# A change to a kernel

A Trainium2 kernel in Tile. Each change is traced through the code before it is run; then its result is given, and at the end why.

## The inputs

From the reference program:

~~~python
D_MODEL = 1024
BATCH = 1
SEQ = 256
DEPTH = 4
GRID_W = 64
CTX_LEN = 256
N_MIXERS = 3
D_FF = 4 * D_MODEL
RMS_EPS = 1e-6
ROPE_BASE = 10000.0
Q_BLOCK = 128
FOURIER_GROUPS = 4
DIFF_HEADS = D_MODEL // 128
DIFF_HEAD_DIM = D_MODEL // (2 * DIFF_HEADS)
DIFF_V_DIM = 2 * DIFF_HEAD_DIM
MLA_HEADS = 16
MLA_NOPE_DIM = 64
MLA_ROPE_DIM = 32
MLA_V_DIM = 64
MLA_Q_RANK = 256
MLA_KV_RANK = 128
MLA_DOWN = MLA_Q_RANK + MLA_KV_RANK + MLA_ROPE_DIM
N_FOURIER = (DEPTH + 2) // 3
N_DIFF = (DEPTH + 1) // 3
N_MLA = DEPTH // 3
DEPTH_2 = 1
N_META = 16
MIX_WIDTH = D_MODEL
POOL_WIDTH = MIX_WIDTH // 2
POOL_WINDOWS = (2, 4, 8, 16)
N_POOL_GROUPS = 4
POOL_GROUP = POOL_WIDTH // N_POOL_GROUPS
GLA_HEADS = 4
GLA_VDIM = MIX_WIDTH - POOL_WIDTH
GLA_HEAD_V = GLA_VDIM // GLA_HEADS
GLA_KDIM = GLA_VDIM // 2
GLA_HEAD_K = GLA_KDIM // GLA_HEADS
GATE_RANK = 16
GATE_NORMALIZER = 16.0
CHUNK = 64
N_GROUPS = 4
EXPERTS_PER_GROUP = 4
N_EXPERTS = N_GROUPS * EXPERTS_PER_GROUP
EPS = 1e-6
def setup_inputs(seed=0):
    out = dict(first_inputs(seed))
    for name, value in second_inputs(seed + 1).items():
        if name != "x":
            out[name + "_2"] = value
    return out
def setup_inputs(seed=0):
    import zlib
    import numpy as np
    out = dict(_drawn_inputs(seed))
    spreads = {}
    factors = {'diff_lambda_q1': 7.6,
     'diff_subln_g': 3.131,
     'mla_q_norm_g': 8.0,
     'mla_kv_norm_g': 8.0,
     'b_router_group_2': 21.829,
     'b_router_expert_2': 4.819}
    for name, (base, spread) in spreads.items():
        noise = np.random.default_rng([zlib.crc32(name.encode()), seed]).standard_normal(out[name].shape)
        drawn = base * np.exp(spread * noise) if base else spread * noise
        out[name] = __import__('jax').numpy.asarray(drawn.astype(out[name].dtype))
    for name, factor in factors.items():
        out[name] = (out[name] * factor).astype(out[name].dtype)
    return out
~~~

## The kernel

This version passes the check below. Parts that the changes do not touch are left out, as marked.

~~~python
import math
from collections import deque
from contextlib import ExitStack
from itertools import chain
import numpy as np
import concourse.bass as bass
import concourse.tile as tile
from concourse import mybir
from concourse.masks import make_identity
F32 = mybir.dt.float32
F32R = mybir.dt.float32r
I32 = mybir.dt.int32
# ... lines 13 to 16 left out
P = 128
D = 1024
NT = D // P
LAT = 256
TOK = 512
FF = 4096
EPS = 1e-6
UC = 1024
BANKS = {"a": 3, "b": 2, "w": 3}
HL_BUFS = 5
RAW_BUFS = 4
META = 16
# ... lines 29 to 35 left out
def _rows(w, kt):
    n = w.shape[1]
    return w.reshape(kt, P, n).transpose(1, 0, 2).reshape(P, kt * n)
# ... lines 39 to 107 left out
def second_units(u, mt):
# ... lines 109 to 114 left out
    for c in (0, 512):
        for q in range(4):
            u.append((UC, lambda i, c=c, q=q: _rows(i["w_out_2"][0][q * 256:(q + 1) * 256, c:c + 512], 2)))
    for e in range(16):
        for q in range(4):
            u.append((UC, lambda i, e=e, q=q: _rows(np.concatenate(
# ... lines 121 to 134 left out
def _tables():
# ... lines 136 to 140 left out
    s0 = sin[:, :P].copy()
    s0[:, 0] = 0
    c2 = np.concatenate([cos[:, :P], s0, nyq, np.zeros((256, P - 1))], axis=1)
    t["dft_ch"] = _rows(c2, 2).astype(np.float32)
    t["dft_seq"] = _rows(np.concatenate([cos, sin], axis=1), 2).astype(np.float32)
    t["dft_half"] = _rows(np.concatenate([cos[:, :P + 1], np.zeros((256, 1)), s0], axis=1), 2).astype(np.float32)
# ... lines 147 to 151 left out
    t["rope_diff"] = np.concatenate([np.tile(c, (2, 1)), np.tile(s, (2, 1))], axis=1)
    c, s = _rope(4, 32)
    t["rope_mla"] = np.concatenate([s, c, c, s])
    start = np.ones((P, SEQ2), np.float32)
    start[:, [0] + [e + 1 for e in CHUNK_ENDS[:-1]]] = 0
    t["chunk_start"] = start
    i = np.arange(P)
    causal = (i[:, None] <= i[None, :]) & (i[:, None] // 64 == i[None, :] // 64)
    t["iota"] = np.tile(np.arange(1, P + 1, dtype=np.float32)[None], (P, 1))
    t["upto"] = (i[:, None] <= i[None, :]).astype(np.float32)
    t["causal"] = causal.astype(np.int32)
    return t
# ... lines 164 to 170 stand in the diff
    a["g_mix"] = _cols(i["norm_mix_g"])
    a["g_mlp"] = _cols(i["norm_mlp_g"])
    a["g_last"] = _cols(np.stack([i["final_g"], i["norm_mix_w_2"][0]]))
    a["four_b"] = _cols(i["fourier_b"])
    lam = np.stack([i["diff_lambda_q1"][0], i["diff_lambda_q2"][0],
                    i["diff_lambda_k1"][0], i["diff_lambda_k2"][0]])
    a["lam"] = np.broadcast_to(lam[None], (P, 4, 64))
    a["subln"] = i["diff_subln_g"][0][:, None]
    a["g_q"] = _cols(i["mla_q_norm_g"][0])
    a["g_kv"] = _cols(i["mla_kv_norm_g"][0])
    a["meta"] = _rows(i["meta_tokens_2"].T, 8)
    a["gate_up"] = i["w_gate_up_2"][0]
# ... lines 183 to 188 left out
    a["router"] = _rows(np.concatenate([i["w_router_group_2"][0], i["w_router_expert_2"][0]], axis=1), 8)
    a["g_out"] = np.broadcast_to(i["final_norm_w_2"][None], (P, D))
    a["route_b"] = np.broadcast_to(rb[None], (P, 20))
    units = _weight_units(stages)
# ... lines 193 to 199 left out
class Weights:
    def __init__(s, b, widths):
# ... lines 202 to 204 left out
        s.raw, s.hl = {}, {}
# ... lines 206 to 209 left out
    def load(s):
        while s.loaded < len(s.widths) and s.loaded < s.done + RAW_BUFS + len(s.more):
            u = s.loaded
            k = (u - s.start) % (RAW_BUFS + len(s.more)) - RAW_BUFS
            if k < 0:
                s.raw[u] = s.b.fix.tile([P, UC], F32, name=f"raw{u}", tag="raw", bufs=RAW_BUFS)
            else:
                s.raw[u] = s.more[k]
            w = s.widths[u]
            step = 512 if s.more and u == s.start else w
            for c in range(0, w, step):
                s.b.nc.sync.dma_start(s.raw[u][:, c:c + step], s.b.a["ws"][bass.ds(s.rows[u], P), c:c + step])
            s.loaded += 1
    def piece(s):
# ... lines 224 to 226 left out
        if s.part == 0:
            s.hl[u] = tuple(s.b.fix.tile([P, UC], F32R, name=f"{n}{u}", tag=n, bufs=HL_BUFS)
# ... lines 229 to 232 left out
        hi, lo = s.hl[u]
        s.b.split(s.raw[u][:, c], hi[:, c], lo[:, c])
        s.part += 1
        if s.part * step >= w:
            s.part = 0
            s.done += 1
            del s.raw[u]
            s.load()
        return True
    def tick(s, n=3):
        for _ in range(n):
            if not s.piece():
                break
    def take(s):
# ... lines 247 to 250 left out
        return s.hl[u]
    def free(s, n=1):
        for _ in range(n):
            del s.hl[s.freed]
            s.freed += 1
class Builder:
    def __init__(s, ctx, tc, a, out, stages, dump):
        s.ctx, s.tc, s.nc, s.a, s.out, s.dump = ctx, tc, tc.nc, a, out, dump
        nc = s.nc
        s.fix = ctx.enter_context(tc.tile_pool(name="fix", bufs=1))
        s.ps = ctx.enter_context(tc.tile_pool(name="ps", bufs=1, space=PSUM))
        s.stages = stages
        s.cond = s.const("cond", [P, 8, 2])
        widths = [c for c, _ in _weight_units(stages)]
        s.w = Weights(s, widths[:len(widths) - EXPERT_UNITS] if 4 in stages else widths)
# ... lines 266 to 272 stand in the diff
        s.ident = s.fix.tile([P, P], F32, name="ident")
        make_identity(nc, s.ident)
        s.ones = s.fix.tile([P, 32], F32, name="ones")
        nc.vector.memset(s.ones, 1.0)
        t = s.fix.tile([P, TOK], F32, name="thirty", tag="tmp", bufs=4)
        nc.vector.memset(t, 1.0 / 32)
        s.thirty_r = s.fix.tile([P, P], F32R, name="thirty_r")
        nc.vector.tensor_copy(s.thirty_r, t[:, :P])
        s.eps = s.fix.tile([P, 1], F32, name="eps")
        nc.vector.memset(s.eps, EPS)
        s.hhi = s.fix.tile([P, NT, TOK + 2], F32R, name="hhi")
        s.hlo = s.fix.tile([P, NT, TOK + 2], F32R, name="hlo")
        s.scale, s.behind = None, []
# ... lines 286 to 291 left out
        s.modt, s.amod = {}, {}
        s.acc = {}
    def const(s, name, shape, pool=None, dt=F32):
        t = (pool or s.fix).tile(shape, dt, name=f"c_{name}")
        v = t
        if len(shape) == 3:
            v = t.rearrange("p a b -> p (a b)")
        src = s.a[name]
        if len(src.shape) == 3:
            src = src.rearrange("p a b -> p (a b)")
        s.nc.sync.dma_start(v, src)
        return t
    def bank(s, name, tag):
        return s.ps.tile([P, TOK], F32, name=name, tag=tag, bufs=BANKS[tag])
    def split(s, src, hi, lo):
        s.nc.scalar.copy(hi, src)
        return s.nc.vector.tensor_sub(lo, src, hi.bitcast(F32))
    def mm(s, out, terms, start=True, stop=True):
        n = len(terms)
        for i, (lh, ll, rh, rl) in enumerate(terms):
            f, l = start and i == 0, stop and i == n - 1
            s.nc.tensor.matmul(out, lh, rh, start=f, stop=False)
            s.nc.tensor.matmul(out, ll, rh, start=False, stop=False)
            last = s.nc.tensor.matmul(out, lh, rl, start=False, stop=l)
        return last
    def streams(s, n):
        return [(r, slice(r * LAT, (r + 1) * LAT)) for r in range(n // LAT)]
    def sq_acc(s, src, q=0):
        n = src.shape[-1]
        k, acc, last = s.acc.get(q, (0, None, None))
        tag, bufs = ("acc", 2) if k == 0 else ("sq", 3)
        new = s.fix.tile([P, SEQ2], F32, name="sq", tag=tag, bufs=bufs)[:, :n]
        s.nc.scalar.activation(new, src, AF.Square)
        if k == 0:
            acc = new
        elif k < NT - 1:
            s.added = s.nc.vector.tensor_add(acc, acc, new).ins
        else:
            last = new
        s.acc[q] = (k + 1, acc, last)
        if s.scale is not None:
            hi, lo, a = s.hhi[:, k, LAT:TOK], s.hlo[:, k, LAT:TOK], s.scale[:, k, 0:1]
            s.nc.scalar.activation(hi, src, AF.Copy, scale=a)
            s.behind.append((lo, src, a, hi.bitcast(F32)))
            if k < 5 or k > 5:
                with ExitStack() as ctx:
                    if k > 5:
                        ctx.enter_context(s.tc.issue_after(s.added))
                    for v in s.behind:
                        s.nc.vector.scalar_tensor_tensor(*v, op0=ALU.mult, op1=ALU.subtract)
                s.behind = []
    def col_rsqrt(s, accs, n, ch, name, tag="b"):
# ... lines 344 to 350 left out
        rs = s.fix.tile([P, 4], F32, name=f"rs_{name}", tag="rs", bufs=4)
# ... lines 352 to 356 left out
    def row_rsqrt(s, accs, n, ch, name, tag="b"):
        rs = s.col_rsqrt(accs, n, ch, name, tag)
# ... lines 359 to 364 left out
    def rsqrt(s, out, src, scale, eps=None):
        nc, (p, w) = s.nc, src.shape
        v = s.fix.tile([P, 16], F32, name="rsv", tag="rsv", bufs=4)[:p, :w]
        q = s.fix.tile([P, 16], F32, name="rsq", tag="rsq", bufs=4)[:p, :w]
        if eps is None:
            root = nc.scalar.activation(q, src, AF.Sqrt, bias=s.eps[:p], scale=scale)
            nc.vector.tensor_scalar(v, src, scale, EPS, op0=ALU.mult, op1=ALU.add)
        else:
            nc.vector.scalar_tensor_tensor(v, src, scale, eps, op0=ALU.mult, op1=ALU.add)
# ... lines 374 to 377 left out
        return root.ins, nc.vector.scalar_tensor_tensor(out, v, 1.5, q, op0=ALU.add, op1=ALU.mult).ins
    def rstd(s, n, name, q=0):
        _, acc, last = s.acc.pop(q)
        return s.row_rsqrt([acc, last], n, D, name)
    def norm_h(s, q, a, b, name):
# ... lines 383 to 385 left out
        for ct in range(NT):
            u = s.fix.tile([P, LAT], F32, name="u", tag="u", bufs=3)
            hi, lo = s.hhi[:, ct, c], s.hlo[:, ct, c]
            nc.vector.scalar_tensor_tensor(u, s.x[:, ct, c], a[:, ct, q:q + 1], r[:, :LAT], op0=ALU.mult, op1=ALU.mult)
            nc.scalar.activation(hi, u, AF.Identity, bias=b[:, ct, q:q + 1])
            nc.vector.scalar_tensor_tensor(lo, u, b[:, ct, q:q + 1], hi.bitcast(F32), op0=ALU.add, op1=ALU.subtract)
    def norm_mix(s, l):
        return lambda q: s.norm_h(q, s.amod[l][:, 0], s.modt[l][:, 0:8], f"mix{l}")
    def norm_mlp(s, l):
        return lambda q: s.norm_h(q, s.amod[l][:, 1], s.modt[l][:, 24:32], f"mlp{l}")
    def late_mix(s, l):
        b = s.fix.tile([P, NT, 2], F32, name="fb32", tag="fb32")
        s.fb = tuple(s.fix.tile([P, NT, 2], F32R, name=f"fb{q}", tag=f"fb{q}") for q in range(2))
        s.nc.vector.memset(b, 0.0)
        s.nc.vector.tensor_scalar(b[:, :, 0], s.modt[l][:, 0:8, 0], 16.0, None, op0=ALU.mult)
        s.split(b, *s.fb)
        s.scale = s.amod[l][:, 0]
        def after(q):
            _, acc, last = s.acc.pop(q)
            s.scale, s.late = None, s.col_rsqrt([acc, last], LAT, D, f"mix{l}{q}")
        return after
    def late_norm(s, l):
        b = s.modt[l][:, 24:32, 0:1].to_broadcast([P, NT, 2])
        s.split(b, s.hhi[:, :, TOK:], s.hlo[:, :, TOK:])
        s.scale = s.amod[l][:, 1]
        def after(q):
            s.scale, s.late = None, s.rstd(LAT, f"mlp{l}{q}", q)
        return after
    def mod_steps(s, l, pool, parts=((0, 1), (2, 3), (4, 5)), bufs=4):
        nc = s.nc
        raws, order = deque(), deque((c, kt) for part in parts for kt in range(NT) for c in part)
        def load():
            if order:
                c, kt = order.popleft()
                raws.append(pool.tile([P, UC], F32, name=f"mw{l}_{c}{kt}", tag="mraw", bufs=bufs))
                s.mod_dma = nc.sync.dma_start(raws[-1], s.a["mod_w"][l, kt * P:(kt + 1) * P, c * UC:(c + 1) * UC])
        s.mod_tiles(l)
        for _ in range(bufs):
            load()
        for part in parts:
            m = len(part)
            n = m * LAT
            ps = s.bank(f"mod{l}_{part[0]}", "a")
            for kt in range(NT):
                ws = [raws.popleft() for _ in part]
                for j in range(4):
                    nc.tensor.matmul(ps[32 * j:32 * j + 32, :n], s.csilu[:, 2 * kt:2 * kt + 32], ws[j * m // 4][:, j * n % UC:j * n % UC + n],
# ... lines 433 to 439 stand in the diff
            s.mod_rows(l, part[0], m, sb)
            yield
    def mod_tiles(s, l):
        if l not in s.modt:
            s.modt[l] = s.fix.tile([P, 48, 2], F32, name=f"modt{l}", tag="modt", bufs=3)
            s.amod[l] = s.fix.tile([P, 2, NT, 2], F32, name=f"amod{l}", tag="amod", bufs=3)
    def mod_rows(s, l, c, m, sb):
        nc = s.nc
        tp = s.bank(f"modtp{l}_{c}", "b")
        for q in range(2 * m):
            nc.tensor.transpose(tp[:, q * P:(q + 1) * P], sb[:, q * P:(q + 1) * P], s.ident)
        v = tp[:, :m * LAT].rearrange("p (q j x) -> p j q x", q=2 * m, j=4)
        ct = slice(8 * c, 8 * c + 8 * m)
        nc.vector.tensor_add(s.modt[l][:, ct].rearrange("p (j q) x -> p j q x", j=4), v[:, :, :, 0:2],
                             s.mod_b[:, l, ct].rearrange("p (j q) -> p j q", j=4).unsqueeze(3).to_broadcast([P, 4, 2 * m, 2]))
        for k, g in ((1, s.g_mix), (4, s.g_mlp)):
            if c <= k < c + m:
                nc.vector.scalar_tensor_tensor(s.amod[l][:, k // 4], s.modt[l][:, 8 * k:8 * k + 8], 1.0,
                                               g[:, l, :].unsqueeze(2).to_broadcast([P, NT, 2]), op0=ALU.add, op1=ALU.mult)
    def mod_sums(s, l, pool, cs=(0, 1, 2), bufs=4):
        nc = s.nc
        raws, order = deque(), deque((c, kt, z) for c in cs for kt in range(NT) for z in range(2))
        def load():
            if order:
                c, kt, z = order.popleft()
                raws.append(pool.tile([P, UC], F32, name=f"mw{l}_{c}{kt}{z}", tag="mraw", bufs=bufs))
                c0 = c * 2048 + z * UC
                nc.sync.dma_start(raws[-1], s.a["mod_w"][l, kt * P:(kt + 1) * P, c0:c0 + UC])
        s.mod_tiles(l)
        for _ in range(bufs):
            load()
        for c in cs:
            streams = range(2 if l == 1 or (l == 2 and c == 0) else 1)
            acc = [pool.tile([P, 2048], F32, name=f"macc{l}_{c}{r}", tag=f"macc{r}", bufs=1) for r in streams]
            for kt in range(NT):
                for z in range(2):
                    w = raws.popleft()
                    for r in streams:
                        a, k = acc[r][:, z * UC:(z + 1) * UC], s.csilu[:, 2 * kt + r:2 * kt + r + 1]
                        if kt == 0:
                            with s.tc.issue_after(s.anchors[0]):
                                nc.scalar.activation(a, w, AF.Copy, scale=k)
                        else:
                            for h in range(0, UC, MOD_STEP):
                                v = slice(h, h + MOD_STEP)
                                with s.tc.issue_after(s.anchors[1]):
                                    nc.vector.scalar_tensor_tensor(a[:, v], w[:, v], k, a[:, v], op0=ALU.mult, op1=ALU.add)
                    load()
                    yield
# ... lines 489 to 493 left out
            sb = s.fix.tile([P, TOK], F32, name=f"modsb{l}_{c}", tag="tmp", bufs=4)
            nc.scalar.copy(sb, ps)
            yield
            s.mod_rows(l, 2 * c, 2, sb)
            yield
    def residual(s, ct, ps, gates, streams, stats=True):
        for q, c in streams:
            s.nc.vector.scalar_tensor_tensor(s.x[:, ct, c], ps[:, c], gates[:, ct, q:q + 1], s.x[:, ct, c],
                                             op0=ALU.mult, op1=ALU.add)
            if stats:
                s.sq_acc(s.x[:, ct, c], q)
                if stats == "last":
                    s.gain_last(ct)
    def gain_last(s, ct):
        v, hi, lo = s.x[:, ct, LAT:], s.hhi[:, ct, META:SEQ2], s.hlo[:, ct, META:SEQ2]
        s.nc.scalar.activation(v, s.x[:, ct, :LAT], AF.Copy, scale=s.g_last[:, 0, ct:ct + 1])
        s.sq_acc(v, 1)
# ... lines 511 to 517 stand in the diff
            s.mm(ps[:, c], [(u[0][:, k * P:(k + 1) * P], u[1][:, k * P:(k + 1) * P], hi[:, k, c], lo[:, k, c])
                            for k in ks], start=0 in ks, stop=NT - 1 in ks)
        if head:
            us = [s.w.take() for _ in range(head)]
            pss = [s.bank(f"gk{m}", "wwwaa"[m]) for m in range(head)]
            cols = [slice(0, w)] if late or together or n == LAT else [c for _, c in streams]
            for c in cols:
                for k in range(NT):
                    for m in range(head):
                        part(pss[m], us[m], c, [k])
                        if c is cols[-1] and k == NT - 1:
# ... lines 529 to 534 stand in the diff
            u, ps = s.w.take(), s.bank(f"gk{m}", "w")
            part(ps, u, slice(0, w), range(NT))
            s.w.free()
            evac(m, ps, streams)
            s.w.tick()
        if tail:
            us = [s.w.take() for _ in range(tail)]
            for q, c in streams:
                for z, u in enumerate(us):
                    m = mts - tail + z
                    ps = s.bank(f"gk{m}_{q}", ("abb", "www")[q][z] if late else "wa"[q])
                    part(ps, u, c, range(NT))
                    if q == len(streams) - 1:
                        s.w.free()
                    evac(m, ps, [(q, c)])
                    if q == len(streams) - 1:
                        s.w.tick()
                if after:
                    after(q)
        elif after:
            after(0)
    def mlp(s, l, n, filler, after):
        nc = s.nc
        gates = s.modt[l][:, 40:48]
        streams = s.streams(n)
        with s.tc.tile_pool(name=f"mlp{l}", bufs=1) as ph:
            fill = filler(ph)
            hid = {}
            if n == LAT:
                rms = ph.tile([P, LAT], F32, name="rms")
                nc.vector.tensor_copy(rms, s.late[:, :LAT])
                src, w = [v[:, :, LAT:] for v in (s.hhi, s.hlo)], LAT + 2
            else:
                src = w = None
            def up(c):
                hid[c] = tuple(ph.tile([P, 4, n], F32R, name=f"hid{q}_{c}", tag=f"hid{q}", bufs=2)
                               for q in range(2))
                def evac(m, ps, _):
                    r = s.fix.tile([P, TOK], F32, name="relu", tag="tmp", bufs=4)
# ... lines 574 to 580 left out
                    q = s.fix.tile([P, TOK], F32, name="relu2", tag="tmp", bufs=4)
                    nc.scalar.activation(q[:, :n], r[:, :n], AF.Square)
                    s.anchors = nc.scalar.copy(hid[c][0][:, m], q[:, :n]).ins, nc.vector.tensor_sub(
                        hid[c][1][:, m], q[:, :n], hid[c][0][:, m].bitcast(F32)).ins
                    for _ in range(((1, 2, 0, 0)[l]) if c else 2 * (l == 0)):
                        next(fill, None)
                s.gemm_k8(n, evac, mts=4, head=(4 if n == LAT else 3) if c == 0 else 0, src=src, w=w)
            def part(ps, u, m, hl, c):
                s.mm(ps[:, c], [(u[0][:, k * 256 + m * P:][:, :P], u[1][:, k * 256 + m * P:][:, :P],
                                 hl[0][:, k, c], hl[1][:, k, c]) for k in range(4)])
            def down(c):
                hl = hid.pop(c)
                for z in range(4):
                    u = s.w.take()
                    for m in range(2):
                        ps = s.bank(f"dn{c}_{z}{m}", "a")
                        part(ps, u, m, hl, slice(0, n))
                        if m == 1:
                            s.w.free()
                        s.residual(2 * z + m, ps, gates, streams, stats=c == 7 and ("last" if l == 3 else True))
                        s.w.tick(0 if z > 0 and c == 7 and l == 2 else 2)
                    for _ in range((1, 1 + z % 2, 1, 0)[l]):
                        next(fill, None)
            def last_down(c):
                hl = hid.pop(c)
# ... lines 606 to 628 left out
            else:
                if l == 3:
                    s.meta_tokens()
                elif l + 1 in s.stages:
                    after = s.late_mix(l + 1)
# ... lines 634 to 638 left out
    def biased(s, gb, gates):
        def evac(ct, ps, streams):
# ... lines 641 to 646 left out
    def fourier_tables(s, ph):
        m1 = s.const("m1", [P, 3], ph)
        fb = s.const("four_b", [P, 2, NT], ph)
        tabs = []
        for name, w, u in (("dft_ch", 384, 258), ("dft_seq", 512, 512)):
            raw = ph.tile([P, 1024], F32, name=f"raw_{name}", tag="rawtab", bufs=1)
            s.nc.sync.dma_start(raw[:, :2 * w], s.a[name])
            tabs.append([ph.tile([P, 2, u], F32R, name=f"{name}{q}") for q in range(2)])
            s.split(raw[:, :2 * w].rearrange("p (k c) -> p k c", k=2)[:, :, :u], *tabs[-1])
        s.tables = m1, fb, *tabs
    def fourier(s, l, n, fill):
        nc, j = s.nc, l // 3
        modt = s.modt[l]
        with s.tc.tile_pool(name=f"four{l}", bufs=1) as ph:
            m1, fb, (chh, chl), (sqh, sql) = s.tables
            gb = ph.tile([P, NT, 2], F32, name="gb")
# ... lines 663 to 666 left out
            def stage1(g):
                hi = ph.tile([P, nt, 258], F32R, name=f"abh{g}", tag="abh", bufs=2)
                lo = ph.tile([P, nt, 258], F32R, name=f"abl{g}", tag="abl", bufs=2)
                ab[g] = (hi, lo)
                for t in range(nt):
                    ps = s.bank(f"s1_{g}{t}", "aaab"[(2 * g + t) % 4])
                    c, r = slice(LAT + t * P, LAT + (t + 1) * P), s.late[:, t:t + 1]
                    s.mm(ps[:, :258], [(s.hhi[:, 2 * g + k, c], s.hlo[:, 2 * g + k, c], chh[:, k], chl[:, k])
                                       for k in range(2)])
                    s.anchors = nc.scalar.activation(hi[:, t], ps[:, :258], AF.Copy, scale=r).ins, \
                        nc.vector.scalar_tensor_tensor(lo[:, t], ps[:, :258], r, hi[:, t].bitcast(F32),
                                                       op0=ALU.mult, op1=ALU.subtract).ins
                    next(fill, None)
            def stage2(g):
                hi, lo = ab.pop(g)
                pp, pq = s.bank(f"p{g}", "w"), s.bank(f"q{g}", "w")
                def shift(ps, f):
                    s.mm(ps, [(chh[:, k, f], chl[:, k, f], s.fb[0][:, 2 * g + k], s.fb[1][:, 2 * g + k])
                              for k in range(2)], start=False, stop=False)
                main = [(hi[:, t, 0:P], lo[:, t, 0:P], sqh[:, t, 0:256], sql[:, t, 0:256]) for t in range(2)]
                s.mm(pp[:, :n], main[:1], stop=False)
                shift(pp[:, 0:2], slice(0, P))
                s.mm(pp[:, :n], main[1:], start=False)
                main = [(hi[:, t, P:256], lo[:, t, P:256], sqh[:, t, 256:512], sql[:, t, 256:512]) for t in range(2)]
                s.mm(pq[:, :n], main[:1], stop=False)
                s.mm(pq[0:1, :n], [(hi[:, t, 256:257], lo[:, t, 256:257], sqh[:, t, 0:256], sql[:, t, 0:256])
                                   for t in range(2)], start=False, stop=False)
                shift(pq[0:1, 0:2], slice(256, 257))
                s.mm(pq[:, :n], main[1:], start=False)
                sp = ph.tile([P, n], F32, name="sp", tag="sp", bufs=1)
                sq = ph.tile([P, n], F32, name="sq2", tag="sq2", bufs=1)
                nc.scalar.copy(sp, pp[:, :n])
                nc.scalar.copy(sq, pq[:, :n])
                for k, (src, sc, other) in enumerate(((sq, 1, pp), (sp, 0, pq))):
                    f = s.fix.tile([P, TOK], F32, name="f", tag="tmp", bufs=4)
                    nc.vector.scalar_tensor_tensor(f[:, :n], src, m1[:, sc:sc + 1], other[:, :n],
                                                   op0=ALU.mult, op1=ALU.add)
                    s.split(f[:, :n], fhi[:, 2 * g + k], flo[:, 2 * g + k])
            stage1(0)
            for g in range(4):
                if g + 1 < 4:
                    stage1(g + 1)
                stage2(g)
                with s.tc.issue_after(s.anchors[0]), s.tc.issue_after(s.anchors[1]):
                    s.w.tick()
            for _ in fill:
                pass
            nc.vector.tensor_mul(gb, modt[:, 16:24, :], fb[:, j, :].unsqueeze(2).to_broadcast([P, NT, 2]))
            s.gemm_k8(n, s.biased(gb, modt[:, 16:24]), src=(fhi, flo), after=s.late_norm(l))
    def fourier_first(s):
        nc = s.nc
# ... lines 718 to 792 stand in the diff
                cosr = [[Fm[z][:, 2 * g + k, :, 0:H + 1] for z in range(2)] for k in range(2)]
                s.mm(vp, [(ch[0][:, k, 0:P], ch[1][:, k, 0:P], *cosr[k]) for k in range(2)])
                for k in range(2):
                    for z in range(2):
                        nc.tensor.matmul(vq, ch[0][:, k, 2 * P:3 * P], cosr[k][z], start=k + z == 0, stop=False)
                last = s.mm(vq[:, :, 0:P], [(ch[0][:, k, P:2 * P], ch[1][:, k, P:2 * P], Fm[0][:, 2 * g + k, :, H + 1:],
# ... lines 799 to 805 stand in the diff
                nc.scalar.copy(rp[:, :, 0:P - 1], vp[:, :, P - 1:0:-1])
                nc.scalar.activation(rsp[:, :, 0:P - 1], vp[:, :, P - 1:0:-1], AF.Copy, scale=m1[:, 0:1])
                on_act = nc.scalar.copy(rq[:, :, 0:P - 1], vq[:, :, P - 1:0:-1]).ins
                fa, fb_ = (s.fix.tile([P, 2, LAT], F32, name=n, tag="tmp", bufs=4) for n in ("fa", "fb"))
                stt = nc.vector.scalar_tensor_tensor
                m = slice(0, P - 1)
                stt(fa[:, :, 0:H], sq, m1[:, 1:2], vp, op0=ALU.mult, op1=ALU.add)
                nc.vector.tensor_add(fb_[:, :, 0:H], sp, vq)
                stt(fa[:, :, H:], rq[:, :, m], m1[:, 0:1], rp[:, :, m], op0=ALU.mult, op1=ALU.add)
                on_dve = stt(fb_[:, :, H:], rq[:, :, m], m1[:, 2:3], rsp[:, :, m], op0=ALU.mult, op1=ALU.add).ins
                for k, v in enumerate((fa, fb_)):
# ... lines 817 to 825 stand in the diff
            def evac(*a):
                biased(*a)
# ... lines 828 to 834 stand in the diff
            pass
        modt = s.modt[l]
        with s.tc.tile_pool(name="diff", bufs=1) as ph:
            rope = s.const("rope_diff", [P, 2 * LAT], ph)
            subg = s.const("subln", [P, 1], ph)
            lamv = s.const("lam", [P, 4, 64], ph)
            nc.vector.tensor_mul(lamv[:, 0:2], lamv[:, 0:2], lamv[:, 2:4])
            lam = ph.tile([P, 4], F32, name="lam")
            nc.vector.reduce_sum(lam[:, 0:2], lamv[:, 0:2], axis=AX.X)
            nc.scalar.activation(lam[:, 0:2], lam[:, 0:2], AF.Exp)
            nc.vector.tensor_sub(lam[:, 2:3], lam[:, 1:2], lam[:, 0:1])
            nc.vector.tensor_scalar(lam[:, 2:3], lam[:, 2:3], -LAM_INIT, None, op0=ALU.add)
# ... lines 847 to 852 left out
            scale = 64 ** -0.5
# ... lines 854 to 859 left out
            def project_first():
                us = [s.w.take() for _ in range(2)]
                pss = [s.bank(f"pj0{q}", "w") for q in range(2)]
                for q, c in s.streams(TOK):
                    for k in range(NT):
                        for (wh, wl), ps in zip(us, pss):
                            s.mm(ps[:, c], [(wh[:, k * P:(k + 1) * P], wl[:, k * P:(k + 1) * P], s.hhi[:, k, c],
                                             s.hlo[:, k, c])], start=k == 0, stop=k == NT - 1)
                s.w.free(2)
                return pss
            def project(h, which, ps=None):
                if ps is None:
                    wh, wl = s.w.take()
                    ps = s.bank(f"pj{h}{which}", "w")
                    s.mm(ps, [(wh[:, k * P:(k + 1) * P], wl[:, k * P:(k + 1) * P], s.hhi[:, k, :TOK], s.hlo[:, k, :TOK])
                              for k in range(NT)])
                    s.w.free()
                r = s.fix.tile([P, TOK], F32, name="pr", tag="tmp", bufs=4)
                if which == 0:
                    nc.scalar.activation(r, ps, AF.Copy, scale=scale)
                else:
                    nc.scalar.copy(r, ps)
# ... lines 882 to 889 left out
                else:
                    lo = small[h % 2]
                    qk[h, 1] = hi, lo
                for m, (a, b) in enumerate((halves, halves[::-1])):
                    nc.scalar.copy(hi[a, m], r[a])
                    nc.vector.tensor_sub(lo[a, m] if which else hi[b, m], r[a], hi[a, m].bitcast(F32))
                    if which:
                        nc.scalar.copy(hi[b, m], r[a])
# ... lines 898 to 914 left out
            def softmax(h, qt):
# ... lines 916 to 921 left out
                for m in range(2):
# ... lines 923 to 930 left out
                    for z in range(nq):
                        nc.scalar.activation(e[m][:, z], v[:, z], AF.Exp, bias=st[:, 0, m, z:z + 1],
                                             accum_out=st[:, 1, m, z:z + 1])
# ... lines 934 to 951 left out
            def turn(h, qt):
# ... lines 953 to 956 left out
                hi, lo = pt[h, key]
                p = pp.pop((h, qt))
                tp = s.bank(f"tp{h}{qt}", "b")
# ... lines 960 to 978 left out
            def rnorm(heads):
                ss = s.bank(f"ss{heads[0]}", "b")
# ... lines 981 to 1015 left out
            def split(h):
                s.split(o[:, h], s.hhi[:, h, :TOK], s.hlo[:, h, :TOK])
# ... lines 1018 to 1045 left out
            s.gemm_k8(n, lambda ct, ps, streams: s.residual(ct, ps, modt[:, 16:24], streams), head=5, tail=3,
                      after=s.norm_mlp(l), late=True)
    def mla(s, l, n, fill):
        nc = s.nc
        for _ in fill:
            pass
        modt = s.modt[l]
        with s.tc.tile_pool(name="mla", bufs=1) as ph:
# ... lines 1054 to 1056 left out
            scale = 96 ** -0.5
# ... lines 1058 to 1131 left out
            def key(h):
# ... lines 1133 to 1136 left out
                for z in range(2):
                    hi, lo = keys[h // 2 % 2][z]
# ... lines 1139 to 1165 left out
            def turn(h, qt):
# ... lines 1167 to 1169 left out
                tp = s.bank(f"tp{h}{qt}", "b")
# ... lines 1171 to 1175 left out
            def pv(h):
# ... lines 1177 to 1186 left out
                rs = ph.tile([P, 2, 2], F32, name="rsum", tag="rsum", bufs=2)
# ... lines 1188 to 1210 left out
    def second(s):
        nc = s.nc
        with s.tc.tile_pool(name="tail", bufs=1) as tl:
# ... lines 1214 to 1217 left out
            rs = tl.tile([P, 2], F32, name="rs_ffn")
            with s.tc.tile_pool(name="second", bufs=1) as ph:
                state = s.mix_second(ph, h, g, rs)
            with s.tc.tile_pool(name="moe", bufs=1) as mo:
                s.ffn_second(mo, h, rs, *state)
    def meta_tokens(s):
        nc = s.nc
        meta = s.fix.tile([P, TOK], F32, name="meta", tag="tmp", bufs=4)
        sq = meta[:, 2 * P:3 * P].rearrange("p (c t) -> p c t", c=NT)
# ... lines 1227 to 1236 left out
    def mix_second(s, ph, h, g, r_ffn):
# ... lines 1238 to 1248 left out
        rs = s.fix.tile([P, 4], F32, name="rs_mix2", tag="rs", bufs=4)
# ... lines 1250 to 1253 left out
        root, _ = s.rsqrt(rs[:, 2:4], v[:, 0:2], 1.0 / D)
# ... lines 1255 to 1261 left out
        def turned():
            for t in range(2):
                for z in range(2):
                    tp = s.bank(f"ht{t}{z}", "b")
# ... lines 1266 to 1269 left out
        with s.tc.tile_pool(name="mixers", bufs=1) as mx:
            s.mixers(mx, turned)
        return s.out_second(h, g, r_ffn)
    def out_second(s, h, g, rs):
        nc = s.nc
        n = [[v[:, 4 * t:4 * t + 4, LAT:TOK] for v in (s.hhi, s.hlo)] for t in range(2)]
        ss = s.fix.tile([P, 4], F32, name="ss", tag="rs", bufs=4)
        nT = {}
        def finish(t, z, ps):
            c = slice(z * 512, (z + 1) * 512)
            nc.vector.tensor_add(h[t][:, c], h[t][:, c], ps)
            tp = s.bank(f"nT{t}{z}", "b")
# ... lines 1282 to 1332 left out
    def ffn_second(s, mo, h, rs, lg, n, later):
# ... lines 1334 to 1337 left out
        ss = mo.tile([P, 4], F32, name="ss_out")
# ... lines 1339 to 1353 left out
    def mixers(s, mx, turned):
# ... lines 1355 to 1357 left out
        gb = s.const("gate_b", [P, 2], mx)
# ... lines 1359 to 1367 left out
        ps = s.bank("glr", "w")
# ... lines 1369 to 1378 left out
        def gates():
# ... lines 1380 to 1413 left out
        def turn(src, j, dst, dstm):
            c = slice(j * P, (j + 1) * P)
            tp = s.bank(f"t2_{j}", "b")
# ... lines 1417 to 1452 left out
        kt = new([P, 2, LAT], "kt")
# ... lines 1454 to 1486 left out
        for q, (rows, src, vals) in enumerate(((slice(0, 16), kem, vm), (slice(0, 64), ket[:, 0], v[:, 0]),
                                               (slice(64, P), ket[:, 0], v[:, 0]), (slice(0, 64), ket[:, 1], v[:, 1]))):
# ... lines 1489 to 1513 left out
        ss = s.bank("ss2", "b")
# ... lines 1515 to 1529 left out
            t = s.fix.tile([P, TOK], F32, name="py", tag="tmp", bufs=4)
# ... lines 1531 to 1534 left out
        for h in range(4):
            ps = tile8(12 + h)
            nc.vector.tensor_mul(silu[:, h], ps[:, x], s.rx)
            last = nc.scalar.activation(silu[:, h], silu[:, h], AF.Silu).ins
# ... lines 1539 to 1551 left out
        nc.vector.tensor_tensor(sel, val, mx.unsqueeze(2).to_broadcast([P, n, 4]), op=ALU.is_equal)
# ... lines 1553 to 1555 left out
        nc.vector.tensor_tensor(sel, sel, top.unsqueeze(2).to_broadcast([P, n, 4]), op=ALU.is_equal)
    def route(s, mo, lg_ps, rs, later):
# ... lines 1558 to 1579 left out
        ps = s.bank("rank", "b")
# ... lines 1581 to 1586 left out
        nc.vector.scalar_tensor_tensor(t4[0:1, 0], size[0:1], most[0:1], group_row, op0=ALU.is_equal, op1=ALU.mult,
                                       accum_out=t4[0:1, 1, 0:1])
# ... lines 1589 to 1627 left out
    def slots(s, mo, gs, gl, el, mx, place, ps, upto, ones, iota, rs):
# ... lines 1629 to 1661 left out
        tmp, slot, in0, big = new([2, 4], "rtmp"), new([2, 3], "slot"), new([2, 4], "in0"), new([2, 1], "big")
# ... lines 1663 to 1674 left out
    def experts(s, mo, perm, comb, large, rs, n, h):
# ... lines 1676 to 1690 left out
        def slots():
# ... lines 1692 to 1697 left out
            for z in range(2):
                tp = s.bank(f"back{z}", "b")
# ... lines 1700 to 1703 left out
        def up(e):
            pss = [s.bank(f"gu{e}{b}", "w") for b in blocks(e)]
            for q in range(4):
                u = w.take()
                for b, ps in zip(blocks(e), pss):
                    src, sl = tokens(b)
# ... lines 1710 to 1713 left out
            for b, ps in zip(blocks(e), pss):
                a = s.fix.tile([P, LAT], F32, name="sg", tag="u", bufs=3)
                last = nc.scalar.activation(a, ps[:, :LAT], AF.Silu, scale=rs[:, b:b + 1] if e < 4 else cw[:, b - 2, 4:5])
# ... lines 1717 to 1721 left out
                tp = s.bank(f"hT{e}{b}", "b")
# ... lines 1723 to 1726 left out
        def down(e):
# ... lines 1728 to 1730 left out
            def product(b, z, k, u):
                hi, lo = hid[e, b]
# ... lines 1733 to 1774 left out
    def run(s):
        nc, st = s.nc, s.stages
        none = lambda ph: iter(())
        if st[0] > 0:
# ... lines 1779 to 1783 left out
            after = s.late_mix(3) if st[0] == 3 else s.norm_mix(st[0])
# ... lines 1785 to 1794 left out
        for k, l in enumerate(st):
# ... lines 1796 to 1809 left out
            filler, after = none, lambda q: None
            if nxt < 4:
                filler, after = (lambda ph, nxt=nxt: s.mod_sums(nxt, ph)), s.norm_mix(nxt)
# ... lines 1813 to 1822 left out
def build(tc, a, out, stages=ALL, dump=False):
# ... lines 1824 to 1836 left out
~~~

## The check

Each version is built for the chip and then run in the instruction-level simulator with its race detector on. The run must end, and the outputs must be finite and agree with the reference within bounds. A version can fail by a data race, a semaphore race, a deadlock, NaN or inf, wrong values, a read of memory that it has not written, or a refusal by the build. The simulator fills memory that was never written with NaN and refuses most reads of bytes that still belong to an earlier tile. Tile gives a tile its slot at its first write; tiles of one tag take their slots in the order in which the code first writes them, while other ready work may be reordered; a deadlock over slots is found when the kernel is built.

## Change 1, to the kernel above

~~~diff
--- before.py
+++ after.py
@@ -164,7 +164,8 @@
 def prepare(i, stages=ALL):
     a = dict(_tables())
     x = np.concatenate([i["x"][0], i["ctx"][0]], axis=0)
-    a["x0"] = _rows(x if stages[0] == 0 else x.T, x.shape[0] // P if stages[0] == 0 else NT)
+    a["x0"] = _rows(x, x.shape[0] // P)
+    a["x0T"] = _rows(x.T, NT)
     a["cond"] = _cols(np.stack([i["c"][0], i["c_ctx"]])).transpose(0, 2, 1)
     a["mod_w"] = i["mod_w"]
     a["mod_b"] = _cols(i["mod_b"])
@@ -266,7 +267,7 @@
         s.x = s.fix.tile([P, NT, TOK], F32, name="x")
         if stages[0] > 0:
             for ct in range(NT):
-                nc.sync.dma_start(s.x[:, ct, :], a["x0"][:, ct * TOK:(ct + 1) * TOK])
+                nc.sync.dma_start(s.x[:, ct, :], a["x0T"][:, ct * TOK:(ct + 1) * TOK])
         if stages[0] > 0:
             for n, shape in (("mod_b", [P, 4, 48]), ("g_mix", [P, 4, NT]), ("g_mlp", [P, 4, NT]), ("g_last", [P, 2, NT])):
                 setattr(s, n, s.const(n, shape))
@@ -433,7 +434,8 @@
                                      start=kt == 0, stop=kt == NT - 1, skip_group_check=True)
                 for _ in part:
                     load()
-                yield
+                if m == 2 or kt % 2:
+                    yield
             sb = s.fix.tile([P, TOK], F32, name=f"modsb{l}_{part[0]}", tag="tmp", bufs=4)
             nc.scalar.copy(sb[:, :n], ps[:, :n])
             yield
@@ -511,7 +513,7 @@
         g = s.g_last[:, 1, ct:ct + 1]
         s.nc.scalar.activation(hi, v, AF.Copy, scale=g)
         s.nc.vector.scalar_tensor_tensor(lo, v, g, hi.bitcast(F32), op0=ALU.mult, op1=ALU.subtract)
-    def gemm_k8(s, n, evac, mts=8, head=3, tail=0, src=None, after=None, late=False, together=False, w=None):
+    def gemm_k8(s, n, evac, mts=8, head=3, tail=0, src=None, after=None, late=False, together=False, w=None, each=None):
         hi, lo = src or (s.hhi, s.hlo)
         streams, w = s.streams(n), w or n
         def part(ps, u, c, ks):
@@ -529,6 +531,8 @@
                             s.w.free()
                             evac(m, pss[m], streams)
                             s.w.tick()
+                    if each and k < NT - 1:
+                        each()
         if n == LAT:
             tail = 0
         for m in range(head, mts - tail):
@@ -718,75 +722,85 @@
         H = P + 1
         with s.tc.tile_pool(name="first", bufs=1) as ph:
             xt = ph.tile([P, 4, D], F32, name="xt", tag="big")
+            raws = {}
+            def raw(name, w):
+                raws[name] = ph.tile([P, 768], F32, name=f"raw_{name}", tag="rawtab", bufs=2)[:, :w]
+                nc.sync.dma_start(raws[name], s.a[name])
+            tabs = {}
+            def table(name, w):
+                tabs[name] = hl = [ph.tile([P, w], F32R, name=f"{name}{q}") for q in range(2)]
+                s.split(raws[name], *hl)
+                return [v.rearrange("p (k c) -> p k c", k=2) for v in hl]
             for q in range(4):
                 nc.sync.dma_start(xt[:, q], s.a["x0"][:, q * D:(q + 1) * D])
-            tabs = {}
-            for name, w in (("dft_half", 516), ("dft_ch", 768)):
-                raw = ph.tile([P, 768], F32, name=f"raw_{name}", tag="rawtab")[:, :w]
-                nc.sync.dma_start(raw, s.a[name])
-                tabs[name] = hl = [ph.tile([P, w], F32R, name=f"{name}{q}") for q in range(2)]
-                s.split(raw, *hl)
-            half, ch = ([v.rearrange("p (k c) -> p k c", k=2) for v in tabs[n]] for n in ("dft_half", "dft_ch"))
+                if q == 1:
+                    raw("dft_half", 516)
+            fill = s.mod_steps(0, ph, ((1,), (0,), (2,), (3, 4)), bufs=7)
+            next(fill)
+            s.mod_b = s.const("mod_b", [P, 4, 48])
+            s.g_mix = s.const("g_mix", [P, 4, NT])
+            raw("dft_ch", 768)
             m1 = s.const("m1", [P, 3], ph)
             fb = s.const("four_b", [P, 2, NT], ph)
-            s.mod_b = s.const("mod_b", [P, 4, 48])
-            s.g_mix = s.const("g_mix", [P, 4, NT])
             s.g_mlp = s.const("g_mlp", [P, 4, NT])
             s.g_last = s.const("g_last", [P, 2, NT])
-            fill = s.mod_steps(0, ph, ((0, 1), (2,), (3, 4)))
-            next(fill)
             ss = ph.tile([P, 4], F32, name="ss")
             rs = ph.tile([P, 4], F32, name="rs0")
+            half = None
             for t in range(4):
-                for z in range(2):
-                    q = s.fix.tile([P, TOK], F32, name="sq", tag="tmp", bufs=4)
-                    nc.scalar.activation(q, xt[:, t, z * TOK:(z + 1) * TOK], AF.Square,
-                                         accum_out=(ss if z == 0 else rs)[:, t:t + 1])
-                nc.vector.tensor_add(ss[:, t:t + 1], ss[:, t:t + 1], rs[:, t:t + 1])
+                q = s.x[:, 2 * t:2 * t + 2].rearrange("p a b -> p (a b)")
                 if t % 2 == 0:
+                    nc.scalar.activation(q, xt[:, t], AF.Square, accum_out=ss[:, t:t + 1])
                     continue
+                nc.vector.scalar_tensor_tensor(q, xt[:, t], 1.0, xt[:, t], op0=ALU.mult, op1=ALU.mult,
+                                               accum_out=ss[:, t:t + 1])
                 c = slice(t - 1, t + 1)
                 s.rsqrt(rs[:, c], ss[:, c], 1.0 / D)
                 for u in (t - 1, t):
-                    for z in range(2):
-                        c = slice(z * TOK, (z + 1) * TOK)
-                        q = s.fix.tile([P, TOK], F32, name="xn", tag="tmp", bufs=4)
-                        nc.vector.tensor_scalar(q, xt[:, u, c], rs[:, u:u + 1], None, op0=ALU.mult)
-                        s.split(q, s.hhi[:, 2 * u + z, :TOK], s.hlo[:, 2 * u + z, :TOK])
-            for ct in range(NT):
-                tp = s.bank(f"xT{ct}", "b")
-                for t in range(4):
-                    nc.tensor.transpose(tp[:, t * P:(t + 1) * P], xt[:, t, ct * P:(ct + 1) * P], s.ident)
-                nc.vector.tensor_copy(s.x[:, ct], tp)
+                    v = xt[:, u].rearrange("p (z c) -> p z c", z=2)
+                    hi, lo = (h[:, 2 * u:2 * u + 2, :TOK] for h in (s.hhi, s.hlo))
+                    nc.scalar.activation(hi, v, AF.Copy, scale=rs[:, u:u + 1])
+                    nc.vector.scalar_tensor_tensor(lo, v, rs[:, u:u + 1], hi.bitcast(F32), op0=ALU.mult,
+                                                   op1=ALU.subtract)
+                    if half is None:
+                        half = table("dft_half", 516)
             W = 258
             F = ph.tile([P, NT, 2, W], F32, name="F", tag="big")
+            modt = s.modt[0]
+            for i in range(2 * NT):
+                r, ct = divmod(i, NT)
+                z, c = ct // 4, slice(ct % 4 * P, (ct % 4 + 1) * P)
+                ps = s.bank(f"sd{ct}{r}", "w")
+                s.mm(ps[:, :W], [(s.hhi[:, 4 * r + 2 * t + z, c], s.hlo[:, 4 * r + 2 * t + z, c], half[0][:, t],
+                                  half[1][:, t]) for t in range(2)])
+                nc.scalar.copy(F[:, ct, r], ps[:, :W])
+                if i % 2:
+                    next(fill)
+                if i == 7:
+                    next(fill)
+                if i == 9:
+                    with s.tc.issue_after(s.mod_dma.ins):
+                        s.w.load()
+                if i == 7:
+                    ch = table("dft_ch", 768)
+            Fm = [ph.tile([P, NT, 2, W], F32R, name=f"Fm{z}") for z in range(2)]
             for ct in range(NT):
-                z, c = ct // 4, slice(ct % 4 * P, (ct % 4 + 1) * P)
                 for r in range(2):
-                    ps = s.bank(f"sd{ct}{r}", "w")
-                    s.mm(ps[:, :W], [(s.hhi[:, 4 * r + 2 * t + z, c], s.hlo[:, 4 * r + 2 * t + z, c], half[0][:, t],
-                                      half[1][:, t]) for t in range(2)])
-                    nc.scalar.copy(F[:, ct, r], ps[:, :W])
+                    hi, lo, v = (t[:, ct, r, 1:] for t in (*Fm, F))
+                    a = s.amod[0][:, 0, ct, r:r + 1]
+                    nc.scalar.activation(hi, v, AF.Copy, scale=a)
+                    nc.vector.scalar_tensor_tensor(lo, v, a, hi.bitcast(F32), op0=ALU.mult, op1=ALU.subtract)
+            for _ in range(2):
                 next(fill)
-            next(fill)
-            with s.tc.issue_after(s.mod_dma.ins):
-                s.w.load()
-            modt = s.modt[0]
-            Fm = [ph.tile([P, NT, 2, W], F32R, name=f"Fm{z}") for z in range(2)]
             b16 = ph.tile([P, NT, 2], F32, name="b16")
             nc.vector.tensor_scalar(b16, modt[:, 0:8], 16.0, None, op0=ALU.mult)
             c0 = ph.tile([P, NT, 2], F32, name="c0")
             nc.vector.tensor_mul(c0, F[:, :, :, 0], s.amod[0][:, 0])
             nc.vector.tensor_add(c0, c0, b16)
             s.split(c0, Fm[0][:, :, :, 0], Fm[1][:, :, :, 0])
-            for ct in range(NT):
-                for r in range(2):
-                    hi, lo, v = (t[:, ct, r, 1:] for t in (*Fm, F))
-                    a = s.amod[0][:, 0, ct, r:r + 1]
-                    nc.scalar.activation(hi, v, AF.Copy, scale=a)
-                    nc.vector.scalar_tensor_tensor(lo, v, a, hi.bitcast(F32), op0=ALU.mult, op1=ALU.subtract)
-                if ct < 4:
-                    next(fill)
+            with s.tc.issue_after(s.mod_dma.ins):
+                for ct in range(NT):
+                    nc.sync.dma_start(s.x[:, ct], s.a["x0T"][:, ct * TOK:(ct + 1) * TOK])
             for g in range(4):
                 pp, pq = s.bank(f"p{g}", "wb"[g % 2]), s.bank(f"q{g}", "wb"[g % 2])
                 vp, vq = (v[:, 0:2 * (H + 1)].rearrange("p (r k) -> p r k", r=2) for v in (pp, pq))
@@ -799,7 +813,7 @@
                                       Fm[1][:, 2 * g + k, :, H + 1:]) for k in range(2)], start=False)
                 vp, vq = vp[:, :, 0:H], vq[:, :, 0:H]
                 sp, sq = (ph.tile([P, 2, H], F32, name=n, tag=n) for n in ("sp", "sq0"))
-                rpq = ph.tile([P, 3, 2, H], F32, name="rpq", tag="rawtab")
+                rpq = ph.tile([P, 3, 2, H], F32, name="rpq", tag="rawtab", bufs=2)
                 rp, rq, rsp = rpq[:, 0], rpq[:, 1], rpq[:, 2]
                 nc.scalar.activation(sp, vp, AF.Copy, scale=m1[:, 0:1])
                 nc.scalar.copy(sq, vq)
@@ -817,9 +831,6 @@
                     s.split(v.rearrange("p r k -> p (r k)"), s.hhi[:, 2 * g + k, :TOK], s.hlo[:, 2 * g + k, :TOK])
                 with s.tc.issue_after(on_act), s.tc.issue_after(on_dve):
                     s.w.tick([1, 2, 2, 2][g])
-                with s.tc.issue_after(last.ins):
-                    for _ in range([1, 1, 2, 2][g]):
-                        next(fill)
             gb = ph.tile([P, NT, 2], F32, name="gb")
             nc.vector.tensor_mul(gb, modt[:, 16:24, :], fb[:, 0, :].unsqueeze(2).to_broadcast([P, NT, 2]))
             biased = s.biased(gb, modt[:, 16:24])
@@ -828,7 +839,7 @@
                 for _ in range(2 if a[0] < 2 else 1):
                     next(fill, None)
             s.warm_sqrt()
-            s.gemm_k8(TOK, evac, tail=3, after=s.norm_mlp(0), together=True)
+            s.gemm_k8(TOK, evac, tail=3, after=s.norm_mlp(0), together=True, each=lambda: next(fill))
     def diff(s, l, n, fill):
         nc = s.nc
         for _ in fill:
~~~

### Trace

1. The hunks, in order.
- `prepare`: `x0` is always row-major, and a new `x0T` holds the transposed copy.
- `Builder`: the `stages[0] > 0` load reads `x0T`.
- `mod_steps`: a part with `m == 1` yields only on odd `kt`.
- `gemm_k8`: a new argument `each`, called after each `k < NT - 1` of the head loop.
- `fourier_first`, tables: `raw` and `table` helpers, tag `rawtab` with 2 slots, tag `mraw` with 7 slots, parts `((1,), (0,), (2,), (3, 4))`.
- `fourier_first`, statistics: `s.x` becomes scratch for the squares, and the split goes straight from `xt` to `hhi`/`hlo`. The PE transposes into `s.x` go.
- `fourier_first`, middle: the `sd` loop is renumbered by `i`, `Fm` is built before `b16`, and `s.x` is filled by DMA from `x0T`.
- The g loop: `rpq` has 2 slots, and the block with `for _ in range([1, 1, 2, 2][g])` is removed.
- The last call passes `each=lambda: next(fill)`.

2. Are `x0` and `x0T` the right shapes? x is 512 by 1024. `_rows(x, 4)` gives [128, 4096], read as `q * D` for q = 0..3. `_rows(x.T, 8)` gives [128, 8·512], read as `ct * TOK`. Both agree with their readers.

3. Is the scratch in `s.x` safe? For t = 0, `s.x[:, 0:2]` is flattened to 1024 elements, equal to `xt[:, 0]`; for t = 3 it is `s.x[:, 6:8]`. ScalarE writes even t and VectorE odd t, in separate blocks. The later `nc.sync.dma_start(s.x[:, ct], ...)` overwrites all eight blocks. It touches the same tile, so Tile tracks the write-after-write. The block's `issue_after(s.mod_dma.ins)` only adds a queue edge to an earlier DMA, so no cycle forms there.

4. Are the new operands legal? `scalar_tensor_tensor` with `accum_out` takes `xt[:, t]` twice, both at partition 0, so the Trainium skill's different-quadrant hazard for two SBUF inputs on the Vector engine does not arise. `hi` is [P, 2, 512], and `v`, rearranged with z = 2, is also [P, 2, 512]. The scale `rs[:, u:u + 1]` is written by `s.rsqrt` for c = (0, 1) at t = 1 and (2, 3) at t = 3, before its reads. `ss[:, t]` is written for all four t.

5. Do the tables arrive in time? `raw("dft_half", 516)` at q == 1 and `raw("dft_ch", 768)` precede `table` on each. The half table is made at t = 1, u = 0, before the `sd` loop reads it. The ch table is made at i == 7, before the g loop. `rpq` takes 3·2·129·4 = 3096 bytes and reuses a slot whose raw was last read in `table`. These names have writers before their readers.

6. Space: `mraw` grows by 3·4096 = 12288 bytes and `rawtab` by about 3.1 KB. The total cannot be formed, because several `fix` tiles and the configured limit are not printed. A refusal stays possible but is not shown.

7. The generator is now counted by hand. A part with m = 1 yields after kt = 1, 3, 5, 7, once after `nc.scalar.copy(sb...)` and once after `mod_rows`: 6 yields. Part (3, 4) yields 8 + 2 = 10. The total is 18 + 10 = 28.

The old parts gave 10 each. The rows of part (1,) now exist after call 6, those of (0,) after call 12, those of (2,) after call 18.

8. Consumption. One call comes before the statistics. In the `sd` loop the odd i = 1, 3, ..., 15 give 8, and i == 7 gives one more, so 10 after the loop. The `Fm` loop then reads `s.amod[0][:, 0]`, which `mod_rows(0, 1, 1, sb)` wrote at call 6 (k = 1, c = 1). That is in order.

Two more calls make 12, and `b16` reads `modt[:, 0:8]`, written by part (0,) at call 12. That is exact as well. `s.mod_b` and `s.g_mix` are set after call 1 and first used in call 6.

9. Who then writes `modt[:, 16:24]` before its readers? Part (2,) does, with c = 2 and `ct = slice(16, 24)`, at call 18. Between call 12 and the end of the g loop the printed code makes no call: the removed lines were `for _ in range([1, 1, 2, 2][g]): next(fill)`, and the `if ct < 4: next(fill)` is gone too.

In the old code the calls were 1 + 8 + 1 + 4 + 6 = 20, so parts (0, 1) and (2,) were complete there.

10. Right after the g loop stands the unchanged line `nc.vector.tensor_mul(gb, modt[:, 16:24, :], fb[:, 0, :]...)`. At this point 12 calls are done. Only columns 8:16 and 0:8 of `modt[0]` have been written.

The next call comes from `each` inside `gemm_k8`: seven calls for k = 0..6, numbers 13 to 19, so `mod_rows(0, 2, 1, sb)` is traced at call 18, after the `tensor_mul`. Does Tile's reordering save it? Dependencies follow the traced order, so the later write to 16:24 is a write-after-read and must wait for `gb`. On every schedule `gb` reads columns 16:24 before they are written.

11. Could those bytes hold something else? `mod_tiles` allocates `s.modt[0]` with no memset, and it is the first tile of tag `modt` here. No printed line writes 16:24 earlier. The read meets unwritten memory, NaN in this simulator, and `biased(gb, ...)` would carry it onward.

12. Remaining places. In `biased`, the direct `gates` argument is used in `evac`, reached at k = 7, after call 19, so that operand is in time; only `gb` is early. `each` cannot exhaust the generator: 12 + 7 = 19 of 28. The calls in `evac` have a default. `norm_mlp(0)` needs part (3, 4); 9 yields remain after call 19 and `evac` drains some of them.

For `s.w.load()` at i == 9, seven calls have been made and the DMA it follows already exists.

13. Weighing: the early read of `modt[:, 16:24]` is certain on every schedule and comes well before the outputs. NaN in `gb` and then in the outputs is its consequence, and a space refusal is only possible. The forecast is a failure by a read of memory that was never written, at the `tensor_mul` into `gb`.

Verdict before the run: it reads memory that it has not written, or goes out of bounds (chance of passing: 3 in 100).

### Result

The version read memory that it had not written, or went out of bounds.

~~~text
RuntimeError: Attempt to read data for sbuf tensor modt0_95 (id: 19) accessed memory that's uninitialized
~~~

## Trying a fix

Steps 9 to 11 found it: `modt0_95` is the tile `modt{l}` with l = 0; 95 and id 19 are likely the build's own numbering. The `tensor_mul` must be traced after call 18; the first `evac`, after call 19, suits and keeps `each` interleaved.

~~~diff
--- before.py
+++ after.py
@@ -833,7 +833,8 @@
                     s.w.tick([1, 2, 2, 2][g])
             gb = ph.tile([P, NT, 2], F32, name="gb")
-            nc.vector.tensor_mul(gb, modt[:, 16:24, :], fb[:, 0, :].unsqueeze(2).to_broadcast([P, NT, 2]))
             biased = s.biased(gb, modt[:, 16:24])
             def evac(*a):
+                if a[0] == 0:
+                    nc.vector.tensor_mul(gb, modt[:, 16:24, :], fb[:, 0, :].unsqueeze(2).to_broadcast([P, NT, 2]))
                 biased(*a)
                 for _ in range(2 if a[0] < 2 else 1):
~~~

With `together=True`, `evac` gets m = 0 once, first of all, after 19 calls, so `gb` reads columns written at call 18 and every `biased` call follows it. The head and middle evacuations bring the count to 26; the second tail evacuation reaches 28, before `norm_mlp(0)` reads part (3, 4). No tile is added. What remains is a second fault hidden behind the first, such as a race around the DMA into `s.x`; that seems less likely than a pass. Chance of passing: 86 in 100.

The patched version passed the check.

The pass bears out the cause and agrees with the count, and shows no second fault behind the first within the check; the patched version was not run on a chip. The patch cures the fault: the write is now traced before the read. It keeps every hunk and gives up only the early multiply, which now stands between the last products for m = 0 in the head loop and the first `biased`; the last products for m = 1 and m = 2 come after it. "likely the build's own numbering" is a guess that nothing printed settles.

## Why change 1 failed

The deciding rule is the code's: `mod_rows` writes a slice of `modt` only when enough `next(fill)` calls have been made, and Tile orders a read and a write as they are traced. Before the change the `[1, 1, 2, 2][g]` calls brought the count to 20 ahead of the multiply. A chip would be harmed too, by the code's order: stale bytes would enter `gb` (not run).

The trace in hindsight. Steps 7 to 10 decided it, and their counts hold: 6 + 6 + 6 calls needed, 12 made, 28 yields in all. Step 12's count of 9 left after call 19 holds too.

The carrying of NaN into later results, in steps 11 and 13, was not reached, since the read itself was refused. Step 6 rested on unprinted tiles, and step 12's reading of `biased` on left-out lines. The try rests on the same lines where it takes `gb` to be read only when `biased` is called. The patched version contains the other edits, so within the check it settles the space doubt, the scratch in `s.x` and the late `x0T` loads together; no run tested one of them alone.

To carry over. Where a change reorders or re-paces a generator whose `next` calls write a tile piece by piece, count the calls needed for each piece and the calls made before each reader of it, including readers the diff leaves unchanged.
